# A change to a kernel

A Trainium2 kernel in raw Bass for eight cores. Each change is traced through the code before it is run; then its result is given, and at the end why.

## The inputs

From the reference program:

~~~python
D_MODEL = 1024
BATCH = 1
SEQ = 512
DEPTH = 1
N_META = 16
D_RNN = D_MODEL
N_RNN_BLOCKS = 4
RNN_BLOCK = D_RNN // N_RNN_BLOCKS
CONV_WIDTH = 4
LRU_C = 8.0
POOL_WINDOWS = (2, 4, 8, 16)
N_POOL_GROUPS = len(POOL_WINDOWS)
D_POOL = D_MODEL // 2
POOL_GROUP = D_POOL // N_POOL_GROUPS
N_BRANCH = 2
D_IN_PROJ = 2 * D_RNN + D_POOL + N_BRANCH * D_MODEL
PEER_HEADS = 8
PEER_NKEYS = 128
N_EXPERTS = PEER_NKEYS * PEER_NKEYS
PEER_DK = 256
PEER_HALF = PEER_DK // 2
PEER_TOPK = 16
PEER_TOKENS_PER_STEP = 256
ALPHA = (2.0 * DEPTH) ** 0.25
BETA = (8.0 * DEPTH) ** -0.25
LN_EPS = 1e-5
kernel_name = "hybrid_rglru_pool_peer_deepnorm"
_drawn_inputs = setup_inputs
def setup_inputs(seed: int = 0) -> dict:
    key = jax.random.key(seed)
    ks = jax.random.split(key, 26)
    f32 = jnp.float32
    nrm = lambda k, shape, scale: jax.random.normal(k, shape, f32) * scale
    L = DEPTH
    u_a = jax.random.uniform(ks[11], (L, D_RNN), f32, minval=0.9, maxval=0.999)
    a_base = u_a ** (1.0 / LRU_C)
    return {
        "x": nrm(ks[0], (BATCH, SEQ, D_MODEL), 1.0),
        "meta": nrm(ks[1], (N_META, D_MODEL), 1.0),
        "ln_in_g": 1.0 + nrm(ks[2], (D_MODEL,), 0.02),
        "ln_in_b": nrm(ks[3], (D_MODEL,), 0.02),
        "w_in": nrm(ks[4], (L, D_MODEL, D_IN_PROJ), D_MODEL ** -0.5),
        "conv_w": nrm(ks[5], (L, CONV_WIDTH, D_RNN), CONV_WIDTH ** -0.5),
        "conv_b": nrm(ks[6], (L, D_RNN), 0.01),
        "w_rg": nrm(ks[7], (L, N_RNN_BLOCKS, RNN_BLOCK, RNN_BLOCK), RNN_BLOCK ** -0.5),
        "b_rg": nrm(ks[8], (L, N_RNN_BLOCKS, RNN_BLOCK), 0.01),
        "w_ig": nrm(ks[9], (L, N_RNN_BLOCKS, RNN_BLOCK, RNN_BLOCK), RNN_BLOCK ** -0.5),
        "b_ig": nrm(ks[10], (L, N_RNN_BLOCKS, RNN_BLOCK), 0.01),
        "lru_L": jnp.log(a_base) - jnp.log1p(-a_base),
        "w_proj_a": nrm(ks[12], (L, D_RNN, D_MODEL), D_RNN ** -0.5),
        "pool_w": nrm(ks[13], (L, N_POOL_GROUPS, POOL_GROUP, POOL_GROUP), POOL_GROUP ** -0.5),
        "pool_scale": 1.0 + nrm(ks[14], (L, D_POOL), 0.02),
        "w_proj_b": nrm(ks[15], (L, D_POOL, D_MODEL), D_POOL ** -0.5),
        "w_out": nrm(ks[16], (L, D_MODEL, D_MODEL), BETA * D_MODEL ** -0.5),
        "ln1_g": 1.0 + nrm(ks[17], (L, D_MODEL), 0.02),
        "ln1_b": nrm(ks[18], (L, D_MODEL), 0.02),
        "w_q": nrm(ks[19], (L, D_MODEL, PEER_HEADS * PEER_DK), D_MODEL ** -0.5),
        "sub_keys": nrm(ks[20], (L, PEER_HEADS, 2, PEER_NKEYS, PEER_HALF), PEER_HALF ** -0.5),
        "expert_u": nrm(ks[21], (L, N_EXPERTS, D_MODEL), D_MODEL ** -0.5),
        "expert_v": nrm(ks[22], (L, N_EXPERTS, D_MODEL), BETA),
        "ln2_g": 1.0 + nrm(ks[23], (L, D_MODEL), 0.02),
        "ln2_b": nrm(ks[24], (L, D_MODEL), 0.02),
    }
def setup_inputs(seed=0):
    import zlib
    import numpy as np
    out = dict(_drawn_inputs(seed))
    spreads = {}
    factors = {'b_rg': 46.517, 'b_ig': 35.107, 'pool_scale': 3.332, 'ln2_g': 8.487, 'ln2_b': 8.286}
    for name, (base, spread) in spreads.items():
        noise = np.random.default_rng([zlib.crc32(name.encode()), seed]).standard_normal(out[name].shape)
        drawn = base * np.exp(spread * noise) if base else spread * noise
        out[name] = __import__('jax').numpy.asarray(drawn.astype(out[name].dtype))
    for name, factor in factors.items():
        out[name] = (out[name] * factor).astype(out[name].dtype)
    return out
~~~

## The kernel

This version passes the check below. Parts that the changes do not touch are left out, as marked.

~~~python
from contextlib import ExitStack
import concourse.bass as bass
from concourse import mybir
F32 = mybir.dt.float32
F32R = mybir.dt.float32r
U32 = mybir.dt.uint32
ALU = mybir.AluOpType
ACT = mybir.ActivationFunctionType
AX_X = mybir.AxisListType.X
CORES = 8
P = 128
D = 1024
HD = D // 2
META = 16
N = 512
OWN = N // CORES
SEQ = META + N
C = D // P
CONV = 4
POOL_GROUPS = 4
WINDOWS = (2, 4, 8, 16)
PW = OWN + 16
HEADS = 8
KEYS = 128
TOPK = 16
ROUNDS = HEADS // 2
SLOTS = ROUNDS * TOPK
ALPHA = 2.0 ** 0.25
EPS = 1e-5
LRU_C = 8.0
NEG = -3.0e38
TILES = ((SEQ - OWN, OWN), (0, P), (P, P), (2 * P, P), (3 * P, SEQ - OWN - 3 * P))
NT = len(TILES)
OWN_TILE = 0
SPREAD_TILE = 1
SPLIT_ORDER = (1, 2, 0, 3, 4)
SPAN = (slice(0, 2 * P), slice(2 * P, SEQ))
X_UNITS = [(0, 0), (1, 0), (0, 1), (1, 1)] + [(c, half) for c in range(2, C) for half in range(2)]
X_AT = {unit: u for u, unit in enumerate(X_UNITS)}
CW, CB, BR, BI, LL, PSC, GIN, BIN, MASK = 0, 32, 40, 48, 56, 64, 68, 76, 84
RESETS = N // OWN - 1
NPAR = MASK + RESETS
RING = 16
BUFS = 8
PIECES = ((0,), (1,), (2, 3))
HEAD_COLS = 2 * P
GLA_FILL = (2, 3, 5, C, C, C)
GLB_FILL = (0, 0, 0, 4, 6, C)
RETRIEVE_AT = {6 + TOPK * rd: rd + 1 for rd in range(ROUNDS - 1)}
WARM = (16, 1, 4, 8)
SPLIT_SLOTS = 2
OUT_ORDER = (0, 1, 4, 5, 2, 3, 6, 7)
def logits(fill):
    return [(kind, k) for kind, ends in (("gla", GLA_FILL), ("glb", GLB_FILL))
            for k in range(ends[fill - 1] if fill else 0, ends[fill])]
STREAM = ([("gr", 0), ("gr", 1), ("rnn", 0), ("gr", 2), ("rnn", 1)] + [("gr", k) for k in range(3, C)]
# ... lines 57 to 61 left out
POS = {name: i for i, name in enumerate(STREAM)}
CONSUMED = {}
for _name in STREAM:
    CONSUMED[_name] = 1 + sum((other[0] == "rnn") == (_name[0] == "rnn") for other in STREAM[:POS[_name]])
RNN = [("x", 0), ("x", 1), ("x", 2), ("x", 3), ("g", 0), ("x", 4), ("x", 5), ("g", 1), ("x", 6), ("x", 7),
       ("g", 2), ("g", 3)]
SQUARED = (5, 6, 7)
RNN_AT = {name: m for m, name in enumerate(RNN)}
class Steps:
    def __init__(self, eng, sem):
        self.eng, self.sem, self.n = eng, sem, 0
    def done(self, ins):
        ins.then_inc(self.sem, 1)
        self.n += 1
    def wait(self):
        self.eng.wait_ge(self.sem, self.n)
def layer(nc, xs_d, ln_d, par_d, ident_d, pair_d, sel_d, iota_d, poolw_d, wgr_d, wgl_d, wxp_d, wrnn_d,
          wpa_d, wpb_d, wo_d, wq_d, keys_d, uv_d, out_d):
    def size(shape, dt=F32):
        n = 4
        for s in shape[1:]:
            n *= s
        return (n + 31) // 32 * 32
    top = [(nc.sbuf_base + 63) // 64 * 64]
    def place(name, shape, dt, cursor=top):
        t = nc.alloc_sbuf_tensor_at(name, shape, dt, offset=cursor[0])
        cursor[0] += size(shape)
        assert cursor[0] <= nc.sbuf_usable_end, (name, cursor[0] - nc.sbuf_usable_end)
        return t
    ring = place("ring", [P, RING, D], F32)
    ident = place("ident", [P, P], F32)
    alpha_ident = place("alpha_ident", [P, P], F32)
    pair = place("pair", [P, P], F32)
    sel2 = place("sel2", [P, OWN], F32)
    iota = place("iota", [P, TOPK], F32)
    par = place("par", [P, NPAR], F32)
    halfb = place("halfb", [P, 2 * C], F32)
    lam = place("lam", [P, 12, C], F32)
    stats = place("stats", [P, NT, 12], F32)
    mv = place("mv", [P, NT, 2], F32)
    nmean = place("nmean", [P, 1], F32)
    ssq = place("ssq", [P, 1], F32)
    sdev = place("sdev", [P, NT], F32)
    rstd = place("rstd", [P, NT], F32)
    nstat = place("nstat", [P, 2, 10], F32)
    ln1_rows = place("ln1_rows", [P, P], F32)
    ln1_cols = place("ln1_cols", [P, 2, 2, HD // P], F32)
    ones = place("ones", [P, OWN], F32)
    eps = place("eps", [P, 1], F32)
    htown = place("htown", [P, D], F32)
    ht32 = place("ht32", [P, C, PW], F32)
    gr = place("gr", [P, HD], F32)
    gelt = gr
    mgt = gr
# ... lines 116 to 132 left out
    X = place("X", [P, C, SEQ], F32, r)
    at_a = r[0]
    A = place("A", [P, 4, SEQ], F32, r)
    at_m = [r[0]]
    M = place("M", [P, 4, SEQ], F32, r)
    squares = place("squares", [P, D], F32, [r[0]])
    at_late = [r[0] + 2 * SEQ * 4]
    RT = place("RT", [P, 4, SEQ], F32, r)
    at_later = [r[0] + 2 * SEQ * 4]
    IT = place("IT", [P, 4, SEQ], F32, r)
    pooled = [place(f"pooled{g}", [P, C, OWN], F32, (at_late, at_later)[g // 2]) for g in range(POOL_GROUPS)]
    sums = place("sums", [P, 2, C, PW], F32, [at_a])
    assert 2 * C * PW <= 4 * SEQ and 2 * C * OWN <= 2 * SEQ
    htok = place("htok", [P, NT - 1, D], F32, at_x)
    def tile_rows(t):
        rows = TILES[t][1]
        return htown[0:rows, :] if t == OWN_TILE else htok[0:rows, t - 1, :]
    h32 = place("h32", [P, 2, C, P], F32, at_m)
    assert at_x[0] <= at_a and at_m[0] <= at_a + 8 * SEQ * 4
    def transposed_rows(t):
        rows = TILES[t][1]
        return ht32[:, :, PW - OWN:PW] if t == OWN_TILE else h32[:, (t - 1) % 2, :, 0:rows]
# ... lines 155 to 160 left out
    h1dup = place("h1dup", [P, D], F32, r)
# ... lines 162 to 165 left out
    final = place("final", [P, HD], F32, r)
    xn = place("xn", [P, HD], F32, r)
# ... lines 168 to 193 left out
    with ExitStack() as ctx:
        ps = ctx.enter_context(nc.psum_tensor("ps", [P, 8, 512], F32))
        def sem(name):
            return ctx.enter_context(nc.semaphore(name))
        ring_in = [sem(f"ring_in{s}") for s in range(RING)]
        x_in = [sem(f"x_in{k}") for k in range(NT)]
        ln_in, ln1_in, keys_in, wo_in, ident_in, par_in, const_in, pool_in = (
            sem(s) for s in ("ln_in", "ln1_in", "keys_in", "wo_in", "ident_in", "par_in", "const_in", "pool_in"))
        o_done, h1dup_done, h1dup_ready = sem("o_done"), sem("h1dup_done"), sem("h1dup_ready")
        ones_ready, cols_done, cols_ready, spread = sem("ones_ready"), sem("cols_done"), sem("cols_ready"), sem("spread")
        gain_ready = sem("gain_ready")
        alpha_ready = sem("alpha_ready")
        used = sem("used")
        rnn_hi, rnn_split = sem("rnn_hi"), sem("rnn_split")
        dve_step, act_step = sem("dve_step"), sem("act_step")
        one_ready, nmean_ready = sem("one_ready"), sem("nmean_ready")
        var_ready, sd_ready, h_ready = sem("var_ready"), sem("sd_ready"), sem("h_ready")
        tr_done, rows_act, rows_dve, ht_hi_done, ht_split = (
            sem(s) for s in ("tr_done", "rows_act", "rows_dve", "ht_hi_done", "ht_split"))
        gr_ready, gelt_done, gelt_ready, th_ready = (
# ... lines 214 to 224 left out
        pst_ready, pst_done, nvar_ready, nsd_ready, xn_ready, h1_ready = (
            sem(s) for s in ("pst_ready", "pst_done", "nvar_ready", "nsd_ready", "xn_ready", "h1_ready"))
# ... lines 227 to 234 left out
        X_BANK, RI_BANK = (0, 1), (2, 3, 4)
        TR_BANK = ((6, 7), (2, 3), (4, 5), (2, 3), (4, 5))
        GR_BANK, GELT_BANK, GLA_BANK, GLB_BANK = 7, (7, 5), 6, 7
        XP_BANK, POOLT_BANK, MIXT_BANK, YB_BANK, YA_BANK, O_BANK = 5, 5, 5, 5, 4, 3
        MGT_BANK, PST_BANK, H1T_BANK = (0, 1), (1, 2), (2, 0)
        Q_BANK, QT_BANK, S_BANK, F_BANK = (3, 0, 2), (4, 1, 3), (5, 6, 4), (7, 1)
        COLS_BANK, LN_BANK, DUP_BANK, WARM_BANK = 7, ((6, 7), (3, 0)), (1, 2), 2
        QUARTERS = HD // 2
        def ln1_column(i, k):
            half, j = k // (HD // P), k % (HD // P)
            return ln1_cols[:, half, i, j:j + 1]
        def ring_slot(name):
            return POS[name] % RING
        def ring_full(name):
            return ring_in[ring_slot(name)], 16 * (POS[name] // RING + 1)
        def multiplied(kind):
            return used, max(CONSUMED[name] for name in STREAM if name[0] == kind)
        def rnn_multiplied(m):
            kind, k = RNN[m]
            return (x_done, X_AT[(k, 1)] + 1) if kind == "x" else (ri_done, 8 * k + 8)
        block = ctx.enter_context(nc.Block())
        @block.sync
        def _(sp):
            def source(name):
                kind, k = name
                rows = slice(k * P, (k + 1) * P)
                if kind == "rnn":
                    return wrnn_d[k]
                if kind == "xp":
                    return wxp_d[k]
                if kind[0] == "q":
                    return wq_d[k + sum(len(rounds) * C // 2 for rounds in PIECES[:int(kind[1])])]
                if kind in ("gla", "glb"):
                    return wgl_d["gla glb".split().index(kind), rows]
                return {"gr": wgr_d, "ya": wpa_d, "yb": wpb_d}[kind][rows]
            def stream(names):
                for name in names:
                    i = POS[name]
                    if i >= RING:
                        last = STREAM[i - RING]
                        sp.wait_ge(rnn_split if last[0] == "rnn" else used, CONSUMED[last])
                    sp.dma_start(ring[:, i % RING, :], source(name)).then_inc(ring_in[i % RING], 16)
            def rows_in(k):
                row, rows = TILES[k]
                sp.dma_start(tile_rows(k), xs_d[row:row + rows, :]).then_inc(x_in[k], 16)
            for k in range(3):
                rows_in(k)
            stream(STREAM[:6])
            rows_in(3)
            stream(STREAM[6:7])
            rows_in(4)
            stream(STREAM[7:POS[("xp", 0)]])
            sp.dma_start(poolw[:, :, :], poolw_d).then_inc(pool_in, 16)
            for constant, source_d in ((pair, pair_d), (sel2, sel_d), (iota, iota_d)):
                sp.dma_start(constant[:, :], source_d).then_inc(const_in, 16)
            for half in range(2):
                sp.dma_start(ln1_rows[half * C:(half + 1) * C, :], ln_d[half, 0:D].rearrange("(c d) -> c d", d=P))\
                    .then_inc(ln1_in, 16)
            stream(STREAM[POS[("xp", 0)]:])
            sp.wait_ge(out_ready, 1)
            for half in range(2):
                sp.dma_start(out_d[:, half * HD:(half + 1) * HD], final[half * OWN:(half + 1) * OWN, :])\
                    .then_inc(out_stored, 16)
            sp.wait_ge(out_stored, 32)
        @block.gpsimd
        def _(pool):
            G = nc.gpsimd
            pool.wait_ge(x_done, len(X_UNITS))
            for k in range(C):
                G.dma_start(wo[:, k, :], wo_d[k * P:(k + 1) * P, :]).then_inc(wo_in, 16)
            pool.wait_ge(*rnn_multiplied(len(RNN) - 1))
            for half in range(2):
                G.dma_start(ln_rows[half * OWN:half * OWN + 1, :, :, :].rearrange("p n k d -> p (n k d)"),
                            ln_d[half:half + 1, :]).then_inc(ln_in, 16)
            G.dma_start(keys[:, :, :], keys_d).then_inc(keys_in, 16)
            for j in range(SLOTS):
                if j == 0:
                    pool.wait_ge(idx_ready, 1)
                if j == 1 or j and j % 8 == 0:
                    pool.wait_ge(idx_ready, j // 8 + 2)
                if j >= BUFS:
                    pool.wait_ge(v_used, j - BUFS + 1)
                if j < SLOTS - SPLIT_SLOTS:
                    G.indirect_dma_start(uv[:, j % BUFS, :], None, uv_d,
                                         bass.IndirectOffsetOnAxis(ap=idx[:, j:j + 1], axis=0))\
                        .then_inc(uv_in[j % BUFS], 16)
            rows = uv_d.rearrange("e (h d) -> (e h) d", h=2)
            for half in range(2):
                for i in range(SPLIT_SLOTS):
                    slot = (SLOTS - SPLIT_SLOTS + i) % BUFS
                    G.indirect_dma_start(uv[:, slot, half * D:(half + 1) * D], None, rows,
                                         bass.IndirectOffsetOnAxis(ap=last_idx[:, half, i:i + 1], axis=0))\
                        .then_inc(last_v_in[i] if half else uv_in[slot], 16)
        @block.tensor
        def _(pe):
            mm = nc.tensor.matmul
            def three(out, lhi, llo, rhi, rlo, start, stop):
                mm(out, lhi, rhi, start=start, stop=False)
                mm(out, lhi, rlo, start=False, stop=False)
                return mm(out, llo, rhi, start=False, stop=stop)
            def halves(bank, stationary, tile, start, stop):
                for half in range(2):
                    last = mm(ps[half * OWN:(half + 1) * OWN, bank, :], stationary,
                              tile[:, half * HD:(half + 1) * HD], start=start, stop=stop)
                return last
            def own_product(kind, ks, bank, stationary, total):
                for k in ks:
                    pe.wait_ge(*ring_full((kind, k)))
                    halves(bank, stationary(k), ring[:, ring_slot((kind, k)), :], k == 0, k == total - 1)\
                        .then_inc(used, 1)
            def own_rows(k):
                return ht32[:, k, PW - OWN:PW]
            def logits_of(fill):
                for kind, k in logits(fill):
                    own_product(kind, range(k, k + 1), GLA_BANK if kind == "gla" else GLB_BANK, own_rows, C)
# ... lines 350 to 363 left out
            def square_transposes(banks, src, done, at=0, squares=HD // P, per_bank=2, ready=None):
                for b in range(0, squares, per_bank):
                    if ready is not None:
                        pe.wait_ge(ready, b // per_bank + 1)
                    for j in range(b, min(b + per_bank, squares)):
                        out = ps[:, banks[j // per_bank], j % per_bank * P:(j % per_bank + 1) * P]
                        last = nc.tensor.transpose(out, src[:, at + j * P:at + (j + 1) * P], ident[:, :])
                    last.then_inc(done, 1)
            def keep_warm(times, bank):
                for _ in range(times):
                    nc.tensor.transpose(ps[:, bank, 0:P], ident[:, :], ident[:, :])
# ... lines 375 to 388 left out
            def x_chunk(c):
                x_unit(c, 0)
                x_unit(c, 1)
# ... lines 392 to 436 left out
            pe.wait_ge(ln1_in, 32)
            nc.tensor.transpose(ps[:, COLS_BANK, 0:2 * C], ln1_rows[0:2 * C, :], ident[0:2 * C, 0:2 * C]).then_inc(cols_done, 1)
            for k in range(C):
                name = ("xp", k // 2)
# ... lines 441 to 448 left out
                if k % 2 == 1:
                    last.then_inc(used, 1)
            logits_of(2)
            pe.wait_ge(xp_ready, 1)
# ... lines 453 to 458 left out
            for g in range(POOL_GROUPS):
                last = mm(ps[:, MIXT_BANK, g * OWN:(g + 1) * OWN], poolw[:, g, :], poolt[:, g, :],
                          start=True, stop=True)
            last.then_inc(mixt_done, 1)
            pe.wait_ge(cols_ready, 1)
            logits_of(3)
# ... lines 465 to 478 left out
            def merged_out(j):
                return ps[:, MGT_BANK[j // 2], j % 2 * P:(j % 2 + 1) * P]
# ... lines 481 to 486 left out
            for b in range(2):
                pe.wait_ge(mrg_ready, b + 1)
                for j in (2 * b, 2 * b + 1):
                    last = mm(merged_out(j), tha[:, j * P:(j + 1) * P], ident[:, :], start=False, stop=j % 2 == 1)
                last.then_inc(mgt_done, 1)
            def chunk_of(t):
                def rows(k):
                    at = (k % 4) * P + (k // 4) * OWN
                    return t[:, at:at + OWN]
                return rows
            pe.wait_ge(mgt_act, 1)
            pe.wait_ge(wo_in, 16 * C)
            merged_rows = chunk_of(mgt)
            for k in OUT_ORDER:
                if k == 2:
                    pe.wait_ge(mgt_dve, 1)
                last = halves(O_BANK, merged_rows(k), wo[:, k, :], False, k == OUT_ORDER[-1])
            last.then_inc(o_done, 1)
            def norm_rows(n, i):
                for half in range(2):
                    at = half * OWN
                    last = mm(ps[at:at + OWN, LN_BANK[n][i], :], ones[at:at + 1, :], ln_rows[at:at + 1, n, i, :],
                              start=True, stop=True)
                last.then_inc(spread, 1)
            pe.wait_ge(ln_in, 32)
            pe.wait_ge(ones_ready, 1)
            norm_rows(0, 0)
            keep_warm(WARM[1], S_BANK[0])
            pe.wait_ge(const_in, 48)
            pe.wait_ge(pst_ready, 1)
            mm(ps[:, PST_BANK[0], 0:2], pair[:, :], nstat[:, 0, 0:2], start=True, stop=True).then_inc(pst_done, 1)
            norm_rows(0, 1)
            keep_warm(WARM[2], S_BANK[0])
            square_transposes(H1T_BANK, xn, h1t_done, ready=xn_ready)
            h1_rows = chunk_of(h1t)
            for n, rounds in enumerate(PIECES):
                width, at = HEAD_COLS * len(rounds), HEAD_COLS * rounds[0]
                for k in range(C):
                    per = 2 // len(rounds)
                    if n == 0:
# ... lines 527 to 535 left out
                    if k % per == per - 1:
                        last.then_inc(used, 1)
                pe.wait_ge(q_ready, n + 1)
                if n == 1:
# ... lines 540 to 543 left out
                for i, rd in enumerate(rounds):
                    for p in range(2):
                        for half in range(2):
                            key = (4 * half + 2 * (rd % 2) + p) * KEYS
                            query = (2 * rd + p) * P + half * OWN
                            last = mm(ps[half * OWN:(half + 1) * OWN, S_BANK[n], (2 * i + p) * KEYS:(2 * i + p + 1) * KEYS],
                                      qt[:, query:query + OWN], keys[:, rd // 2, key:key + KEYS], start=True, stop=True)
                last.then_inc(s_ready, 1)
                if n == 0:
                    pe.wait_ge(h1_ready, 1)
                    for half in range(2):
                        own = slice(half * OWN, (half + 1) * OWN)
                        mm(ps[:, DUP_BANK[half], :], pair[own, :], h1[own, :], start=True, stop=True).then_inc(h1dup_done, 1)
            for part, bank in enumerate(F_BANK):
                mm(ps[:, bank, 0:QUARTERS], alpha_ident[:, :], h1[:, part * QUARTERS:(part + 1) * QUARTERS],
# ... lines 559 to 561 left out
            for j in range(SLOTS):
# ... lines 563 to 565 left out
                for part, bank in enumerate(F_BANK):
                    for half in range(2):
                        at = D + half * HD + part * QUARTERS
                        last = mm(ps[half * OWN:(half + 1) * OWN, bank, 0:QUARTERS], diag[:, j % 2, :],
                                  uv[:, j % BUFS, at:at + QUARTERS], start=False, stop=j == SLOTS - 1)
                    if part == 0 and j == SLOTS - 1:
                        last.then_inc(first_done, 1)
                last.then_inc(v_used, 1)
                if SLOTS - 9 < j < SLOTS - 3:
                    keep_warm(WARM[3], WARM_BANK)
            pe.wait_ge(pst_ready, 2)
            mm(ps[:, PST_BANK[1], 0:2], pair[:, :], nstat[:, 1, 0:2], start=True, stop=True).then_inc(pst_done, 1)
        @block.scalar
        def _(act):
            S_ = nc.scalar
            ch = Steps(act, act_step)
            S_.dma_start(ident[:, :], ident_d).then_inc(ident_in, 16)
            S_.dma_start(par[:, :], par_d).then_inc(par_in, 16)
            def deviation(t):
                rows = TILES[t][1]
                act.wait_ge(var_ready, max(t, 1))
                S_.activation(sdev[0:rows, t:t + 1], mv[0:rows, t, 1:2], ACT.Sqrt, bias=eps[0:rows, 0:1]).then_inc(sd_ready, 1)
            def row_spread(t):
                act.wait_ge(x_in[t], 16)
                S_.activation(squares[:, :], tile_rows(t), ACT.Copy, scale=-1.0 / D, accum_out=nmean[:, 0:1])\
                    .then_inc(nmean_ready, 1)
                act.wait_ge(nmean_ready, 1)
                ch.done(S_.activation(squares[:, :], tile_rows(t), ACT.Square, bias=nmean[:, 0:1], accum_out=ssq[:, 0:1]))
                ch.wait()
                S_.activation(sdev[:, t:t + 1], ssq[:, 0:1], ACT.Sqrt, bias=eps[:, 0:1], scale=1.0 / D).then_inc(sd_ready, 1)
            def transposed(t):
                rows = TILES[t][1]
                if t >= 3:
                    act.wait_ge(ht_split, 2 * (SPLIT_ORDER.index(t - 2) + 1))
                act.wait_ge(tr_done, 2 * t + 1)
                for c in range(C // 2):
                    ins = S_.activation(transposed_rows(t)[:, c, :], ps[:, TR_BANK[t][0], c * P:c * P + rows],
                                        ACT.Identity, bias=par[:, BIN + c:BIN + c + 1], scale=par[:, GIN + c:GIN + c + 1])
                ins.then_inc(rows_act, 1)
            def weight_high(m):
                act.wait_ge(*ring_full(("rnn", m)))
                if m >= 2:
                    act.wait_ge(*rnn_multiplied(m - 2))
                S_.activation(whi[:, m % 2, :], ring[:, ring_slot(("rnn", m)), :], ACT.Copy).then_inc(rnn_hi, 1)
            def rows_high(t, parts=range(2)):
                row, rows = TILES[t]
                for b in parts:
                    act.wait_ge((rows_act, rows_dve)[b], t + 1)
                    chunks = slice(b * C // 2, (b + 1) * C // 2)
                    S_.activation(ht_hi[:, chunks, row:row + rows], transposed_rows(t)[:, chunks, :], ACT.Copy)\
                        .then_inc(ht_hi_done, 1)
            def x_out(c, half):
                u, cols = X_AT[(c, half)], SPAN[half]
                act.wait_ge(x_done, u + 1)
                if c >= 2:
                    act.wait_ge(conv_done, c - 1)
                S_.activation(xrp[:, c % 2, CONV - 1 + cols.start:CONV - 1 + cols.stop],
                              ps[:, X_BANK[u % 2], 0:cols.stop - cols.start], ACT.Copy).then_inc(x_evac, 1)
            act.wait_ge(one_ready, 1)
            ch.done(S_.activation(lam[:, 11, 1:2], lam[:, 11, 0:1], ACT.Sqrt))
# ... lines 626 to 651 left out
            ch.wait()
            S_.activation(lam[:, 1, :], lam[:, 0, :], ACT.Exp, scale=-1.0).then_inc(lam_e, 1)
            def xc_high(c):
                act.wait_ge(conv_done, c + 1)
                if c >= 4:
                    act.wait_ge(ri_done, 8 * ((c - 4) // 2) + 8)
                S_.activation(xc_hi[:, c % 4, :], X[:, c, :], ACT.Copy).then_inc(xc_hi_done, 1)
            def gates_out(n, outputs=range(4)):
                if n >= 2:
# ... lines 661 to 671 left out
            def decayed(c):
                act.wait_ge(ri_evac, 8 * (c // 2) + 2 * (c % 2) + 2)
                if c >= 4:
                    act.wait_ge(ya_ready, c - 3)
                four = lam[:, 9, c:c + 1]
                S_.activation(A[:, c % 4, :], RT[:, c % 4, :], ACT.Exp, bias=four, scale=four).then_inc(a_done, 1)
            def decay_tanh(c):
                minus = lam[:, 10, c:c + 1]
                S_.activation(M[:, c % 4, :], RT[:, c % 4, :], ACT.Tanh, bias=minus, scale=minus).then_inc(th_done, 1)
            def squared_decay(c):
                eight, rt = lam[:, 8, c:c + 1], RT[:, c % 4, :]
                act.wait_ge(a_done, c + 1)
                act.wait_ge(th_done, c + 1)
                S_.activation(rt, rt, ACT.Exp, bias=eight, scale=eight).then_inc(a2_done, 1)
            def decay(c):
                decayed(c)
                decay_tanh(c)
                if c not in SQUARED:
                    squared_decay(c)
            def multiplier(c):
                act.wait_ge(mm_done, c + 1)
                S_.activation(M[:, c % 4, :], M[:, c % 4, :], ACT.Sqrt).then_inc(mult_done, 1)
            def mixed_out():
                act.wait_ge(mixt_done, 1)
                for g in range(POOL_GROUPS):
                    S_.activation(mixt[:, g, :], ps[:, MIXT_BANK, g * OWN:(g + 1) * OWN], ACT.Copy,
                                  scale=par[:, PSC + g:PSC + g + 1]).then_inc(mixt_ready, 1)
            x_out(0, 1)
            weight_high(2)
# ... lines 701 to 720 left out
            act.wait_ge(cols_done, 1)
            S_.activation(ln1_cols.rearrange("p h i j -> p (h i j)"), ps[:, COLS_BANK, 0:2 * C], ACT.Copy).then_inc(cols_ready, 1)
            act.wait_ge(*multiplied("xp"))
            S_.activation(xp[:, 0:QUARTERS], ps[:, XP_BANK, 0:QUARTERS], ACT.Copy).then_inc(xp_ready, 1)
            decay(1)
            act.wait_ge(poolt_done, 1)
            S_.activation(poolt[:, :, :].rearrange("p g t -> p (g t)"), ps[:, POOLT_BANK, 0:POOL_GROUPS * OWN],
                          ACT.Copy).then_inc(poolt_ready, 1)
            for c in (4, 5):
                x_out(c, 0)
# ... lines 731 to 761 left out
                multiplier(c)
            act.wait_ge(*multiplied("gla"))
            S_.activation(tha[:, :], ps[:, GLA_BANK, :], ACT.Tanh, scale=0.5).then_inc(th_ready, 1)
            act.wait_ge(*multiplied("glb"))
            S_.activation(thb[:, :], ps[:, GLB_BANK, :], ACT.Tanh, scale=0.5).then_inc(th_ready, 1)
            act.wait_ge(mgt_done, 1)
            S_.activation(mgt[:, 0:QUARTERS], ps[:, MGT_BANK[0], 0:QUARTERS], ACT.Copy, scale=0.5).then_inc(mgt_act, 1)
            def half_deviation(n):
                act.wait_ge(nvar_ready, n + 1)
                S_.activation(nstat[:, n, 7:8], nstat[:, n, 6:7], ACT.Sqrt, bias=eps[:, 0:1]).then_inc(nsd_ready, 1)
            half_deviation(0)
            act.wait_ge(h1t_done, 1)
            for k in (0, 1, 4, 5):
                at = k % 4 * P + k // 4 * OWN
                S_.activation(h1t[:, at:at + OWN], ps[:, H1T_BANK[0], at:at + OWN], ACT.Identity,
                              bias=ln1_column(1, k), scale=ln1_column(0, k)).then_inc(h1t_act, 1)
            for n, rounds in enumerate(PIECES):
                cols = slice(HEAD_COLS * rounds[0], HEAD_COLS * (rounds[-1] + 1))
                width = cols.stop - cols.start
                act.wait_ge(*multiplied(f"q{n}"))
                S_.activation(q[:, cols], ps[:, Q_BANK[n], 0:width], ACT.Copy).then_inc(q_ready, 1)
                act.wait_ge(qt_done, n + 1)
                S_.activation(qt[:, cols], ps[:, QT_BANK[n], 0:width], ACT.Copy).then_inc(qt_ready, 1)
                if n == 0:
                    for half in range(2):
                        act.wait_ge(h1dup_done, half + 1)
                        S_.activation(h1dup[:, half * HD:(half + 1) * HD], ps[:, DUP_BANK[half], :], ACT.Copy, scale=2.0)\
                            .then_inc(h1dup_ready, 1)
            def weights_exp(rd):
                act.wait_ge(ce_ready, rd + 1)
                S_.activation(ce[:, rd, :], ce[:, rd, :], ACT.Exp).then_inc(cexp_done, 1)
            weights_exp(0)
            act.wait_ge(h1_ready, 1)
            act.wait_ge(spread, 3)
            S_.activation(gain[:, :], ps[:, LN_BANK[1][0], :], ACT.Copy).then_inc(gain_ready, 1)
            for j in range(SLOTS):
                if j in RETRIEVE_AT:
# ... lines 799 to 803 left out
        def _(dve):
            V = nc.vector
# ... lines 806 to 811 left out
            def row_stats(t):
                rows = TILES[t][1]
                dve.wait_ge(x_in[t], 16)
                for h in range(2):
                    ch.done(V.bn_stats(stats[0:rows, t, 6 * h:6 * h + 6], tile_rows(t)[:, h * HD:(h + 1) * HD]))
                ch.wait()
                V.bn_aggr(mv[0:rows, t, :], stats[0:rows, t, :]).then_inc(var_ready, 1)
            def row_norm(t):
                rows, row = TILES[t][1], tile_rows(t)
                dve.wait_ge(sd_ready, t + 1)
                ch.done(V.reciprocal(rstd[0:rows, t:t + 1], sdev[0:rows, t:t + 1]))
                ch.wait()
                if t == SPREAD_TILE:
                    dve.wait_ge(nmean_ready, 1)
                    centred = V.tensor_scalar(row, row, nmean[:, 0:1], rstd[0:rows, t:t + 1], ALU.add, ALU.mult)
                else:
                    dve.wait_ge(var_ready, max(t, 1))
                    centred = V.tensor_scalar(row, row, mv[0:rows, t, 0:1], rstd[0:rows, t:t + 1], ALU.subtract, ALU.mult)
                centred.then_inc(h_ready, 1)
            def weight_low(m):
                dve.wait_ge(rnn_hi, m + 1)
                V.tensor_tensor(wlo[:, m % 2, :], ring[:, ring_slot(("rnn", m)), :], whi[:, m % 2, :].bitcast(F32),
                                ALU.subtract).then_inc(rnn_split, 1)
            def rows_low(t):
                row, rows = TILES[t]
                for b in range(2):
                    dve.wait_ge(ht_hi_done, 2 * SPLIT_ORDER.index(t) + b + 1)
                    chunks = slice(b * C // 2, (b + 1) * C // 2)
                    V.tensor_tensor(ht_lo[:, chunks, row:row + rows], transposed_rows(t)[:, chunks, :],
                                    ht_hi[:, chunks, row:row + rows].bitcast(F32), ALU.subtract).then_inc(ht_split, 1)
            def transposed(t):
                rows = TILES[t][1]
                dve.wait_ge(tr_done, 2 * t + 2)
                for c in range(C // 2, C):
                    ins = V.tensor_scalar(transposed_rows(t)[:, c, :],
                                          ps[:, TR_BANK[t][1], (c - C // 2) * P:(c - C // 2) * P + rows],
                                          par[:, GIN + c:GIN + c + 1], par[:, BIN + c:BIN + c + 1], ALU.mult, ALU.add)
                ins.then_inc(rows_dve, 1)
# ... lines 850 to 871 left out
            dve.wait_ge(ident_in, 16)
            V.tensor_scalar(alpha_ident[:, :], ident[:, :], ALPHA, None, ALU.mult).then_inc(alpha_ready, 1)
            dve.wait_ge(rows_act, NT + 1)
            before, own = ht32, ht32[:, :, PW - OWN:]
# ... lines 876 to 910 left out
            def conv(c):
                dve.wait_ge(x_evac, X_AT[(c, 1)] + 1)
                x, y = xrp[:, c % 2, :], X[:, c, :]
                halo = x[:, OWN:OWN + RESETS * OWN].rearrange("p (m t) -> p m t", t=OWN)[:, :, 0:CONV - 1]
                ch.done(V.tensor_tensor(halo, halo, cut.unsqueeze(2).to_broadcast([P, RESETS, CONV - 1]), ALU.mult))
                ch.wait()
                w = [par[:, CW + CONV * c + k:CW + CONV * c + k + 1] for k in range(CONV)]
                ch.done(V.tensor_scalar(y, x[:, CONV - 1:], w[CONV - 1], par[:, CB + c:CB + c + 1],
                                        ALU.mult, ALU.add))
                for k in range(CONV - 2, -1, -1):
                    ch.wait()
                    ins = V.scalar_tensor_tensor(y, x[:, k:k + SEQ], w[k], y, ALU.mult, ALU.add)
                    if k:
                        ch.done(ins)
                    else:
                        ins.then_inc(conv_done, 1)
            def xc_low(c):
                dve.wait_ge(xc_hi_done, c + 1)
                V.tensor_tensor(xc_lo[:, c % 4, :], X[:, c, :], xc_hi[:, c % 4, :].bitcast(F32), ALU.subtract)\
                    .then_inc(xc_split, 1)
            def gated_input(c):
                dve.wait_ge(ri_evac, 8 * (c // 2) + 4 + 2 * (c % 2) + 2)
                dve.wait_ge(xc_split, c + 1)
                V.scalar_tensor_tensor(X[:, c, :], IT[:, c % 4, :], 1.0, X[:, c, :], ALU.add, ALU.mult)\
                    .then_inc(gi_done, 1)
            def squared_multiplier(c):
                if c in SQUARED:
                    dve.wait_ge(a_done, c + 1)
                    dve.wait_ge(th_done, c + 1)
                    ch.done(V.tensor_tensor(RT[:, c % 4, :], A[:, c % 4, :], A[:, c % 4, :], ALU.mult))
                    ch.wait()
                else:
                    dve.wait_ge(a2_done, c + 1)
                starts = A[:, c % 4, 0:N].rearrange("p (m t) -> p m t", t=OWN)[:, 1:1 + RESETS, 0:1]
                ch.done(V.tensor_tensor(starts, starts, cut.unsqueeze(2), ALU.mult))
                V.scalar_tensor_tensor(M[:, c % 4, :], RT[:, c % 4, :], 1.0, M[:, c % 4, :], ALU.add, ALU.mult)\
                    .then_inc(mm_done, 1)
            def recurrence(c):
                dve.wait_ge(mult_done, c + 1)
                dve.wait_ge(gi_done, c + 1)
                ch.done(V.tensor_tensor(X[:, c, :], X[:, c, :], M[:, c % 4, :], ALU.mult))
                ch.wait()
                ch.done(V.tensor_tensor_scan(M[:, c % 4, :], A[:, c % 4, :], X[:, c, :], 0.0, ALU.mult, ALU.add))
                ch.wait()
                dve.wait_ge(gelt_ready, 2)
                at = (c % 4) * P + (c // 4) * OWN
                V.scalar_tensor_tensor(yat[:, c, :], M[:, c % 4, SEQ - OWN:SEQ], 0.5, gelt[:, at:at + OWN], ALU.mult,
                                       ALU.mult)\
                    .then_inc(ya_ready, 1)
# ... lines 960 to 973 left out
                weight_low(3 * n + 5)
                for c in (2 * n, 2 * n + 1):
                    gated_input(c)
                weight_low(3 * n + 6)
                xc_low(2 * n + 2)
                xc_low(2 * n + 3)
                for c in (2 * n, 2 * n + 1):
                    squared_multiplier(c)
            recurrence(0)
            recurrence(1)
            conv(6)
            weight_low(10)
            conv(7)
            weight_low(11)
            xc_low(6)
            xc_low(7)
            recurrence(2)
            recurrence(3)
            for c in (4, 5):
# ... lines 993 to 1001 left out
            dve.wait_ge(*multiplied("yb"))
            V.scalar_tensor_tensor(thb[:, :], thb[:, :], 1.0, ps[:, YB_BANK, :], ALU.add, ALU.mult).then_inc(thb_ready, 1)
            dve.wait_ge(*multiplied("ya"))
            for half in range(2):
                cols = slice(half * QUARTERS, (half + 1) * QUARTERS)
                V.scalar_tensor_tensor(tha[:, cols], tha[:, cols], 1.0, ps[:, YA_BANK, cols], ALU.add, ALU.mult)\
                    .then_inc(mrg_ready, 1)
            dve.wait_ge(mgt_done, 2)
            V.tensor_scalar(mgt[:, QUARTERS:], ps[:, MGT_BANK[1], 0:QUARTERS], 0.5, None, ALU.mult).then_inc(mgt_dve, 1)
            def whole_stats(n):
                st = nstat[:, n, :]
                ch.wait()
                V.bn_aggr(st[:, 0:2], stats[:, n, 0:6 * (n + 1)]).then_inc(pst_ready, 1)
                dve.wait_ge(pst_done, n + 1)
                ch.done(V.tensor_tensor(st[:, 4:5], st[:, 0:1], ps[:, PST_BANK[n], 0:1], ALU.subtract))
                ch.wait()
                V.scalar_tensor_tensor(st[:, 6:7], st[:, 4:5], st[:, 4:5], ps[:, PST_BANK[n], 1:2], ALU.mult, ALU.add)\
                    .then_inc(nvar_ready, 1)
                ch.done(V.tensor_copy(st[:, 2:3], ps[:, PST_BANK[n], 0:1]))
            def inverse_deviation(n):
                dve.wait_ge(nsd_ready, n + 1)
                ch.done(V.reciprocal(nstat[:, n, 8:9], nstat[:, n, 7:8]))
                ch.wait()
            dve.wait_ge(o_done, 1)
            ch.done(V.bn_stats(stats[:, 0, 0:6], ps[:, O_BANK, :]))
            whole_stats(0)
            inverse_deviation(0)
            for half in range(2):
                cols = slice(half * QUARTERS, (half + 1) * QUARTERS)
                V.tensor_scalar(xn[:, cols], ps[:, O_BANK, cols], nstat[:, 0, 2:3], nstat[:, 0, 8:9],
                                ALU.subtract, ALU.mult).then_inc(xn_ready, 1)
            dve.wait_ge(cols_ready, 1)
            dve.wait_ge(h1t_done, 2)
            for k in (2, 3, 6, 7):
                at = k % 4 * P + k // 4 * OWN
                V.tensor_scalar(h1t[:, at:at + OWN], ps[:, H1T_BANK[1], at - QUARTERS:at - QUARTERS + OWN],
                                ln1_column(0, k), ln1_column(1, k), ALU.mult, ALU.add).then_inc(h1t_dve, 1)
            dve.wait_ge(spread, 2)
            dve.wait_ge(xn_ready, 2)
            ch.done(V.tensor_tensor(h1[:, :], xn[:, :], ps[:, LN_BANK[0][0], :], ALU.mult))
            ch.wait()
            V.tensor_tensor(h1[:, :], h1[:, :], ps[:, LN_BANK[0][1], :], ALU.add).then_inc(h1_ready, 1)
            def decode(rd, at, bits):
                n = 1 << bits
                skip = 1 if rd == 0 and at == 0 else 0
# ... lines 1047 to 1073 left out
                V.scalar_tensor_tensor(idx[:, rd * TOPK + at + skip:rd * TOPK + at + 8], kk[:, 0, skip:], float(KEYS),
                                       kk[:, 1, skip:], ALU.mult, ALU.add).then_inc(idx_ready, 1)
            def sums_of_pairs(out, n):
                return V.tensor_tensor(out.rearrange("p (a b) -> p a b", b=n),
                                       sv[:, 0, 0:n].unsqueeze(2).to_broadcast([P, n, n]),
                                       sv[:, 1, 0:n].unsqueeze(1).to_broadcast([P, n, n]), ALU.add)
            def retrieve(rd):
# ... lines 1081 to 1120 left out
                ch.done(V.max_index(ci[:, 8:16], cv[:, 8:16], comb2[:, :]))
                V.tensor_scalar(ce[:, rd, :], cv[:, :], cv[:, 0:1], None, ALU.subtract).then_inc(ce_ready, 1)
                ch.wait()
                decode(rd, 8, 4)
            def weigh(rd):
                dve.wait_ge(cexp_done, rd + 1)
                ch.done(V.tensor_reduce(wsum[:, rd, 0:1], ce[:, rd, :], AX_X, ALU.add))
                ch.wait()
                ch.done(V.reciprocal(wsum[:, rd, 1:2], wsum[:, rd, 0:1]))
                ch.wait()
                ch.done(V.tensor_scalar(wts[:, rd * TOPK:(rd + 1) * TOPK], ce[:, rd, :], wsum[:, rd, 1:2], None,
                                        ALU.mult))
                ch.wait()
            def hidden(j):
                dve.wait_ge(uv_in[j % BUFS], 16 * (j // BUFS + 1))
                if j:
                    dve.wait_ge(z_ready, j)
                V.tensor_tensor_reduce(junk[:, :], h1dup[:, :], uv[:, j % BUFS, 0:D], 1.0, 0.0, ALU.mult, ALU.add,
                                       z[:, j:j + 1]).then_inc(z_ready, 1)
            def diagonal(j):
                dve.wait_ge(gz_ready, j + 1)
                if j >= 2:
                    dve.wait_ge(v_used, j - 1)
                V.tensor_scalar(diag[:, j % 2, :], sel2[:, :], gz[:, j:j + 1], wts[:, j:j + 1], ALU.mult, ALU.mult)\
                    .then_inc(diag_ready, 1)
            dve.wait_ge(const_in, 48)
            retrieve(0)
            weigh(0)
# ... lines 1149 to 1151 left out
                    retrieve(RETRIEVE_AT[j])
                    weigh(RETRIEVE_AT[j])
                hidden(j)
                if 0 < j < SLOTS - 1:
                    diagonal(j - 1)
                if j == SLOTS - 2:
                    diagonal(j)
            diagonal(SLOTS - 1)
            dve.wait_ge(first_done, 1)
            ch.done(V.bn_stats(stats[:, 1, 0:6], ps[:, F_BANK[0], 0:QUARTERS]))
            dve.wait_ge(v_used, SLOTS)
            ch.done(V.bn_stats(stats[:, 1, 6:12], ps[:, F_BANK[1], 0:QUARTERS]))
            whole_stats(1)
            dve.wait_ge(gain_ready, 1)
            dve.wait_ge(spread, 4)
            ch.wait()
            for part, bank in enumerate(F_BANK):
                cols = slice(part * QUARTERS, (part + 1) * QUARTERS)
                ch.done(V.scalar_tensor_tensor(final[:, cols], ps[:, bank, 0:QUARTERS], nstat[:, 1, 2:3],
                                               gain[:, cols], ALU.subtract, ALU.mult))
            inverse_deviation(1)
            V.scalar_tensor_tensor(final[:, :], final[:, :], nstat[:, 1, 8:9], ps[:, LN_BANK[1][1], :],
                                   ALU.mult, ALU.add).then_inc(out_ready, 1)
def kernel(x, meta, ln_in_g, ln_in_b, w_in, conv_w, conv_b, w_rg, b_rg, w_ig, b_ig, lru_L,
           w_proj_a, pool_w, pool_scale, w_proj_b, w_out, ln1_g, ln1_b, w_q, sub_keys,
           expert_u, expert_v, ln2_g, ln2_b):
    import numpy as np
    import concourse.bacc as bacc
    from concourse.bass_utils import run_bass_kernel_spmd
    nc = bacc.Bacc("TRN2", target_bir_lowering=False, num_devices=1)
    def columns(v):
        return np.asarray(v).reshape(-1, P).T
    def stationary(w):
        w = np.asarray(w)
        k, n = w.shape
        return w.reshape(k // P, P, n // P, P).transpose(2, 1, 0, 3).reshape(n // P, P, k)
    def query_tiles(rounds):
        heads = np.asarray(w_q)[0].reshape(C, P, 2, ROUNDS, HEAD_COLS)[:, :, :, list(rounds)]
        per = 2 // len(rounds)
        return heads.reshape(C // per, per, P, D // per).transpose(0, 2, 1, 3).reshape(C // per, P, D)
# ... lines 1192 to 1201 left out
    shared = {
# ... lines 1203 to 1206 left out
        "sel_d": np.tile(np.eye(OWN, dtype=np.float32), (2, 1)),
        "iota_d": np.tile(np.arange(TOPK, dtype=np.float32), (P, 1)),
# ... lines 1209 to 1223 left out
    for core in range(CORES):
        rows = META + OWN * (core + 1)
        padding = np.zeros((SEQ - rows, D), seq.dtype)
        cut = (np.arange(1, RESETS + 1) * OWN > SEQ - rows).astype(np.float32)
        in_maps.append({"xs_d": np.concatenate([padding, seq[:rows]]),
                        "par_d": np.ascontiguousarray(np.concatenate([params, np.tile(cut, (P, 1))], axis=1)),
                        **shared})
    def give(name):
        a = in_maps[0][name]
        return nc.dram_tensor(name, a.shape, mybir.dt.from_np(a.dtype), kind="ExternalInput").ap()
    names = ("xs_d", "ln_d", "par_d", "ident_d", "pair_d", "sel_d", "iota_d", "poolw_d", "wgr_d", "wgl_d",
             "wxp_d", "wrnn_d", "wpa_d", "wpb_d", "wo_d", "wq_d", "keys_d", "uv_d")
    out = nc.dram_tensor("out_d", (OWN, D), F32, kind="ExternalOutput")
# ... lines 1237 to 1240 left out
~~~

## The check

Each version is built for the chip and then run in the instruction-level simulator with its race detector on. The run must end, and the outputs must be finite and agree with the reference within bounds. A version can fail by a data race, a semaphore race, a deadlock, NaN or inf, wrong values, a read of memory that it has not written, or a refusal by the build. The simulator fills memory that was never written with NaN and refuses most reads of bytes that still belong to an earlier tile.

## Change 1, to the kernel above

~~~diff
--- before.py
+++ after.py
@@ -103,7 +103,7 @@
     ssq = place("ssq", [P, 1], F32)
     sdev = place("sdev", [P, NT], F32)
     rstd = place("rstd", [P, NT], F32)
-    nstat = place("nstat", [P, 2, 10], F32)
+    nstat = place("nstat", [P, 2, 4], F32)
     ln1_rows = place("ln1_rows", [P, P], F32)
     ln1_cols = place("ln1_cols", [P, 2, 2, HD // P], F32)
     ones = place("ones", [P, OWN], F32)
@@ -201,7 +201,7 @@
             sem(s) for s in ("ln_in", "ln1_in", "keys_in", "wo_in", "ident_in", "par_in", "const_in", "pool_in"))
         o_done, h1dup_done, h1dup_ready = sem("o_done"), sem("h1dup_done"), sem("h1dup_ready")
         ones_ready, cols_done, cols_ready, spread = sem("ones_ready"), sem("cols_done"), sem("cols_ready"), sem("spread")
-        gain_ready = sem("gain_ready")
+        gain_ready, pair_ready = sem("gain_ready"), sem("pair_ready")
         alpha_ready = sem("alpha_ready")
         used = sem("used")
         rnn_hi, rnn_split = sem("rnn_hi"), sem("rnn_split")
@@ -502,6 +502,12 @@
                     pe.wait_ge(mgt_dve, 1)
                 last = halves(O_BANK, merged_rows(k), wo[:, k, :], False, k == OUT_ORDER[-1])
             last.then_inc(o_done, 1)
+            def collected(n, part):
+                for half in range(2):
+                    own, at = slice(half * OWN, (half + 1) * OWN), (2 * part + half) * 6
+                    last = mm(ps[:, PST_BANK[n], at:at + 6], pair[own, :], stats[own, n, 6 * part:6 * part + 6],
+                              start=True, stop=True)
+                return last
             def norm_rows(n, i):
                 for half in range(2):
                     at = half * OWN
@@ -513,8 +519,9 @@
             norm_rows(0, 0)
             keep_warm(WARM[1], S_BANK[0])
             pe.wait_ge(const_in, 48)
+            pe.wait_ge(pair_ready, 1)
             pe.wait_ge(pst_ready, 1)
-            mm(ps[:, PST_BANK[0], 0:2], pair[:, :], nstat[:, 0, 0:2], start=True, stop=True).then_inc(pst_done, 1)
+            collected(0, 0).then_inc(pst_done, 1)
             norm_rows(0, 1)
             keep_warm(WARM[2], S_BANK[0])
             square_transposes(H1T_BANK, xn, h1t_done, ready=xn_ready)
@@ -574,7 +581,9 @@
                 if SLOTS - 9 < j < SLOTS - 3:
                     keep_warm(WARM[3], WARM_BANK)
             pe.wait_ge(pst_ready, 2)
-            mm(ps[:, PST_BANK[1], 0:2], pair[:, :], nstat[:, 1, 0:2], start=True, stop=True).then_inc(pst_done, 1)
+            collected(1, 0)
+            pe.wait_ge(pst_ready, 3)
+            collected(1, 1).then_inc(pst_done, 1)
         @block.scalar
         def _(act):
             S_ = nc.scalar
@@ -768,7 +777,7 @@
             S_.activation(mgt[:, 0:QUARTERS], ps[:, MGT_BANK[0], 0:QUARTERS], ACT.Copy, scale=0.5).then_inc(mgt_act, 1)
             def half_deviation(n):
                 act.wait_ge(nvar_ready, n + 1)
-                S_.activation(nstat[:, n, 7:8], nstat[:, n, 6:7], ACT.Sqrt, bias=eps[:, 0:1]).then_inc(nsd_ready, 1)
+                S_.activation(nstat[:, n, 2:3], nstat[:, n, 1:2], ACT.Sqrt, bias=eps[:, 0:1]).then_inc(nsd_ready, 1)
             half_deviation(0)
             act.wait_ge(h1t_done, 1)
             for k in (0, 1, 4, 5):
@@ -785,7 +794,7 @@
                 if n == 0:
                     for half in range(2):
                         act.wait_ge(h1dup_done, half + 1)
-                        S_.activation(h1dup[:, half * HD:(half + 1) * HD], ps[:, DUP_BANK[half], :], ACT.Copy, scale=2.0)\
+                        S_.activation(h1dup[:, half * HD:(half + 1) * HD], ps[:, DUP_BANK[half], :], ACT.Copy)\
                             .then_inc(h1dup_ready, 1)
             def weights_exp(rd):
                 act.wait_ge(ce_ready, rd + 1)
@@ -980,6 +989,8 @@
                 for c in (2 * n, 2 * n + 1):
                     squared_multiplier(c)
             recurrence(0)
+            dve.wait_ge(const_in, 48)
+            V.tensor_scalar(pair[:, :], pair[:, :], 2.0, None, ALU.mult).then_inc(pair_ready, 1)
             recurrence(1)
             conv(6)
             weight_low(10)
@@ -1009,26 +1020,19 @@
             dve.wait_ge(mgt_done, 2)
             V.tensor_scalar(mgt[:, QUARTERS:], ps[:, MGT_BANK[1], 0:QUARTERS], 0.5, None, ALU.mult).then_inc(mgt_dve, 1)
             def whole_stats(n):
-                st = nstat[:, n, :]
-                ch.wait()
-                V.bn_aggr(st[:, 0:2], stats[:, n, 0:6 * (n + 1)]).then_inc(pst_ready, 1)
                 dve.wait_ge(pst_done, n + 1)
-                ch.done(V.tensor_tensor(st[:, 4:5], st[:, 0:1], ps[:, PST_BANK[n], 0:1], ALU.subtract))
-                ch.wait()
-                V.scalar_tensor_tensor(st[:, 6:7], st[:, 4:5], st[:, 4:5], ps[:, PST_BANK[n], 1:2], ALU.mult, ALU.add)\
-                    .then_inc(nvar_ready, 1)
-                ch.done(V.tensor_copy(st[:, 2:3], ps[:, PST_BANK[n], 0:1]))
+                V.bn_aggr(nstat[:, n, 0:2], ps[:, PST_BANK[n], 0:12 * (n + 1)]).then_inc(nvar_ready, 1)
             def inverse_deviation(n):
                 dve.wait_ge(nsd_ready, n + 1)
-                ch.done(V.reciprocal(nstat[:, n, 8:9], nstat[:, n, 7:8]))
+                ch.done(V.reciprocal(nstat[:, n, 3:4], nstat[:, n, 2:3]))
                 ch.wait()
             dve.wait_ge(o_done, 1)
-            ch.done(V.bn_stats(stats[:, 0, 0:6], ps[:, O_BANK, :]))
+            V.bn_stats(stats[:, 0, 0:6], ps[:, O_BANK, :]).then_inc(pst_ready, 1)
             whole_stats(0)
             inverse_deviation(0)
             for half in range(2):
                 cols = slice(half * QUARTERS, (half + 1) * QUARTERS)
-                V.tensor_scalar(xn[:, cols], ps[:, O_BANK, cols], nstat[:, 0, 2:3], nstat[:, 0, 8:9],
+                V.tensor_scalar(xn[:, cols], ps[:, O_BANK, cols], nstat[:, 0, 0:1], nstat[:, 0, 3:4],
                                 ALU.subtract, ALU.mult).then_inc(xn_ready, 1)
             dve.wait_ge(cols_ready, 1)
             dve.wait_ge(h1t_done, 2)
@@ -1158,19 +1162,19 @@
                     diagonal(j)
             diagonal(SLOTS - 1)
             dve.wait_ge(first_done, 1)
-            ch.done(V.bn_stats(stats[:, 1, 0:6], ps[:, F_BANK[0], 0:QUARTERS]))
+            V.bn_stats(stats[:, 1, 0:6], ps[:, F_BANK[0], 0:QUARTERS]).then_inc(pst_ready, 1)
             dve.wait_ge(v_used, SLOTS)
-            ch.done(V.bn_stats(stats[:, 1, 6:12], ps[:, F_BANK[1], 0:QUARTERS]))
+            V.bn_stats(stats[:, 1, 6:12], ps[:, F_BANK[1], 0:QUARTERS]).then_inc(pst_ready, 1)
             whole_stats(1)
             dve.wait_ge(gain_ready, 1)
             dve.wait_ge(spread, 4)
-            ch.wait()
+            dve.wait_ge(nvar_ready, 2)
             for part, bank in enumerate(F_BANK):
                 cols = slice(part * QUARTERS, (part + 1) * QUARTERS)
-                ch.done(V.scalar_tensor_tensor(final[:, cols], ps[:, bank, 0:QUARTERS], nstat[:, 1, 2:3],
+                ch.done(V.scalar_tensor_tensor(final[:, cols], ps[:, bank, 0:QUARTERS], nstat[:, 1, 0:1],
                                                gain[:, cols], ALU.subtract, ALU.mult))
             inverse_deviation(1)
-            V.scalar_tensor_tensor(final[:, :], final[:, :], nstat[:, 1, 8:9], ps[:, LN_BANK[1][1], :],
+            V.scalar_tensor_tensor(final[:, :], final[:, :], nstat[:, 1, 3:4], ps[:, LN_BANK[1][1], :],
                                    ALU.mult, ALU.add).then_inc(out_ready, 1)
 def kernel(x, meta, ln_in_g, ln_in_b, w_in, conv_w, conv_b, w_rg, b_rg, w_ig, b_ig, lru_L,
            w_proj_a, pool_w, pool_scale, w_proj_b, w_out, ln1_g, ln1_b, w_q, sub_keys,
~~~

### Trace

1. The hunks in order.
- `nstat` shrinks from `[P, 2, 10]` to `[P, 2, 4]`.
- Semaphore `pair_ready` is added.
- PE gains `collected(n, part)`: pairs of K=64 matmuls from `stats` into `PST_BANK[n]`, 6 columns each.
- PE waits `pair_ready`, then runs `collected(0, 0)`. At the end it runs `collected(1, 0)`, waits `pst_ready` 3, and runs `collected(1, 1)`.
- ACT `half_deviation` moves to nstat columns 1 and 2. The `h1dup` copy loses `scale=2.0`.
- DVE waits `const_in` 48 after `recurrence(0)` and doubles `pair` in place.
- `whole_stats` becomes one `bn_aggr` from PSUM. `bn_stats` increments `pst_ready`. The reads of mean and reciprocal move to columns 0 and 3, and a `ch.wait()` becomes `dve.wait_ge(nvar_ready, 2)`.

2. Columns of `nstat`: `bn_aggr` writes 0:2 (mean, variance). ACT reads 1:2 and writes 2:3. The reciprocal reads 2:3 and writes 3:4. Later scalars use 0:1 and 3:4. All lie inside width 4, and no printed line still names columns 4 to 8. The allocator rounds to 32 bytes, so 96 bytes becomes 32 and space only shrinks.

3. Value of `pair`. The old code multiplied `pair[:, :]` by per-half means to form the row mean, and it copied `pair[own, :]` times `h1[own, :]` with `scale=2.0`. Both fit entries of 0.5 where `p % 64 == m % 64`; its host construction is in the omitted part of `kernel`. Doubling gives 1.0, so `h1dup` needs no scale, and that scale is gone. The collecting products copy each half's six statistics to both partition halves. The printed uses of `pair` are these products alone.

4. Could the DVE wait on `const_in` 48 deadlock? SP issues the three constant DMAs just before `stream(STREAM[POS[("xp", 0)]:])`. ACT evacuates `xp` after `multiplied("xp")`, and this precedes `decay(1)`. DVE's printed loop ends with `squared_multiplier(c)` for its pair, including c=1, before `recurrence(0)`, and c=1 waits `a2_done` 2, which `decay(1)` supplies. When DVE reaches the new wait, `xp` has therefore been loaded, and SP had already issued the constants. Nothing behind the wait is needed. Closed by `dve.wait_ge(a2_done, c + 1)`.

5. Is the in-place doubling raced? Three DMAs add 16 each, and only the full 48 passes, so the load has landed. PE's first printed read is behind `pe.wait_ge(pair_ready, 1)`. The later `h1dup` and `collected(1, ...)` reads follow on the same queue. `recurrence(1)` does not touch `pair`. The doubling runs once, so it cannot become 4.0 between uses.

6. Trip n=0. DVE waits `o_done` 1, `bn_stats` writes `stats[:, 0, 0:6]`, and `pst_ready` becomes 1 on completion. PE passes and writes bank 1 columns 0:6 from partitions 0:64 and 6:12 from 64:128. The second carries `pst_done` to 1. DVE waits 1 and reads `0:12`. Every read column is written. The count fields are copied by 1.0, and two equal groups of 512 values give the row's mean and population variance, as the old formula did.

7. Bank 1 before and after. It held `MGT_BANK[1]`, read by DVE before `mgt_dve`, and PE waited `mgt_dve` 1 at k=2. After `pst_done`, PE writes banks 7 (`norm_rows(0, 1)`), 5 (warm) and 2/0 (transposes). `DUP_BANK[0]` is bank 1 but waits `h1_ready`, behind `bn_aggr` through the `nvar_ready`, `nsd_ready` and `xn` chain. No engine meets DVE's read there.

8. Both matmuls of `collected` have `start=True` in one bank. By the Trainium skill's PSUM page the second clears written bits, not data. Neither group is continued, so columns 0:6 keep their values. For n=1 the four single-instruction groups land at 0, 6, 12 and 18, and `bn_aggr` reads 0:24 in full.

9. Row tiles. `pair[own, :]` starts at partition 0, then at 64, with K=64, and both outputs cover all 128 partitions of one bank. The same page says two TensorE writes from different row tiles into one bank × quadrant can raise a collision, with the error at four or more columns; here there are six. Nothing is placed between the two instructions. `h1dup` uses a different bank per half, and `norm_rows` goes to different output quadrants, so those lines do not share this shape. This is a real chip hazard. Whether the check's detector models two instructions of one PE queue as unordered is not shown. The tensor page says MATMULs start and complete in program order, so a detector built on queue order would accept them. This stays the open risk.

10. Trip n=1. The first `bn_stats` raises `pst_ready` to 2, after `first_done` closed bank 7. DVE then waits `v_used` 64, and the second raises it to 3. PE, behind its last expert product, writes bank 2 columns 0:12 after 2 and 12:24 after 3. The last matmul raises `pst_done` to 2. Bank 2 was last written by PE warm transposes; Q and `h1dup` readers finished before the expert products could begin. F banks are 7 and 1, so PE does not touch what DVE reads. `stats[:, 1, :]` held early row statistics, whose aggregation is long complete.

11. Same-engine read after write on DVE. `xn` reads `nstat[:, 0, 0:1]` after `nsd_ready` 1, which ACT gives only after `nvar_ready` 1, incremented by the `bn_aggr` itself. `final` reads `nstat[:, 1, 0:1]` behind `dve.wait_ge(nvar_ready, 2)`. Column 3 is followed by `ch.wait()` in `inverse_deviation`, which also covers the `final` writes counted by `ch.done`. The removed `ch.wait()` calls guarded `bn_stats` results, now read only by PE through `pst_ready`, and the removed `tensor_copy`.

12. Semaphore counts. `pst_ready` has only DVE as producer, values 1 to 3, with waits 1, 2, 3. `pst_done` has PE, values 1 and 2. `nvar_ready` keeps 1 and 2. `ch.n` drops with each removed `ch.done`, since the helper counts both sides. `bn_aggr` has one tensor input, in PSUM, fp32, which VectorE may read; its output is in SBUF. Matmul inputs are SBUF fp32.

13. Weighing: values, counts and waits close. The riskiest new access is the pair of row-tile writes in one PST bank. It rests on PE program order for the check, while the chip page warns of a collision, so a bank conflict is the main alternative. The new PSUM read itself is closed by `dve.wait_ge(pst_done, n + 1)`. The forecast is a pass, with a reserve for that bank rule.

Verdict before the run: it passes the check (chance of passing: 72 in 100).

### Result

The version failed with a data race.

~~~text
PsumBankConflict: PSUM bank conflict (core 0): PE WRITE(ps) and the earlier PE WRITE(ps) both use PSUM bank 1, partitions 0-31, and nothing orders them: the earlier instruction is PE instruction #783 and engine PE is only synchronized with PE instructions through #779. PSUM collision: two Tensor Engine matmuls from different row tiles (stationary operands at SBUF partitions 0 and 64, tiling mode 64x128) write the same PSUM bank quadrant (partitions 0-127 and 0-127) without ordering. The PE array runs different row tiles of one tiling mode concurrently; on trn2 this is NRT error 1004 (PSUM_COLLISION) at 4 or more fp32 columns per matmul and silently wrong sums at 1-2 columns.
Prior Instruction I-1486 :  PE Matmult wait:S[pst_ready]>=1 out=[dt.float32@ps_set+512:[[4096, 128], [1, 6]]] in=[dt.float32@stats_58_set:[[60, 64], [1, 6]], dt.float32@pair_52_set:[[128, 64], [1, 128]]] start_tensor_calc=True stop_tensor_calc=True tile_size=(64, 128) tile_position=(0, 0) 
Current Instruction I-1487 :  PE Matmult out=[dt.float32@ps_set+518:[[4096, 128], [1, 6]]] in=[dt.float32@stats_58_set+3840:[[60, 64], [1, 6]], dt.float32@pair_52_set+8192:[[128, 64], [1, 128]]] start_tensor_calc=True stop_tensor_calc=True tile_size=(64, 128) tile_position=(64, 0)  update:S[pst_done]++1
~~~

## Trying a fix

Step 9 found it: I-1486 and I-1487 are `collected(0, 0)`'s half products, row tiles 0 and 64, both writing PSUM bank 1. Repair needs completion waits between halves and, in bank 2, between `collected(1, 0)` and `collected(1, 1)`; `pst_ready` 3 orders only DVE.

~~~diff
--- before.py
+++ after.py
@@ -202,5 +202,5 @@
         o_done, h1dup_done, h1dup_ready = sem("o_done"), sem("h1dup_done"), sem("h1dup_ready")
         ones_ready, cols_done, cols_ready, spread = sem("ones_ready"), sem("cols_done"), sem("cols_ready"), sem("spread")
-        gain_ready, pair_ready = sem("gain_ready"), sem("pair_ready")
+        gain_ready, pair_ready, row_tile_step = sem("gain_ready"), sem("pair_ready"), sem("row_tile_step")
         alpha_ready = sem("alpha_ready")
         used = sem("used")
@@ -503,4 +503,5 @@
                 last = halves(O_BANK, merged_rows(k), wo[:, k, :], False, k == OUT_ORDER[-1])
             last.then_inc(o_done, 1)
+            row_tiles = Steps(pe, row_tile_step)
             def collected(n, part):
                 for half in range(2):
@@ -508,4 +509,7 @@
                     last = mm(ps[:, PST_BANK[n], at:at + 6], pair[own, :], stats[own, n, 6 * part:6 * part + 6],
                               start=True, stop=True)
+                    if half == 0:
+                        row_tiles.done(last)
+                        row_tiles.wait()
                 return last
             def norm_rows(n, i):
@@ -582,5 +586,6 @@
                     keep_warm(WARM[3], WARM_BANK)
             pe.wait_ge(pst_ready, 2)
-            collected(1, 0)
+            row_tiles.done(collected(1, 0))
+            row_tiles.wait()
             pe.wait_ge(pst_ready, 3)
             collected(1, 1).then_inc(pst_done, 1)
~~~

Each product increments `row_tile_step` on completion and PE waits before the next row tile writes the same bank, so the counts run 1 to 4 with one producer. Every wait is for work already issued, so no deadlock arises. `pst_done` keeps its values 1 and 2. The remaining risk is a fault hidden behind the first: `bn_aggr` reading PSUM, the replaced DVE waits, or a use of `pair` in left-out lines. A pass is likely. Chance of passing: 85 in 100.

The patched version passed the check.

Not each product increments `row_tile_step`, as the text of the try says: of the six, the lower half of each call and the upper half of `collected(1, 0)` do, and the last products of `collected(0, 0)` and `collected(1, 1)` increment `pst_done`. The run accepts the added waits and shows no second fault; the patched version was not run on a chip. The patch cures the fault: one wait parts the halves of each `collected` call and another parts the two calls in bank 2, with none to spare. It keeps the doubled `pair` and the direct `bn_aggr`, and gives up the overlap of the row tiles. No run tested the wait between the calls alone.

## Why change 1 failed

The deciding rule is in the Trainium skill's PSUM page: matmuls of different row tiles of one tiling mode run concurrently and may not write one bank × quadrant unless software orders them; disjoint columns do not help. Before the change, a single product with `pair[:, :]` contracted all 128 partitions, so the statistics product had no second row tile. On a chip the six columns per matmul are enough for error 1004 by that page.

The trace in hindsight. Step 9 found the exact pair of writes, the six columns and the page's warning, and kept them as the open risk, but leaned on queue order for the check: "a detector built on queue order would accept them". The PSUM page makes row tiles of one tiling mode in one bank × quadrant the exception to that reliance. The slice `pair[own, :]` for both halves against an output of `ps[:, PST_BANK[n], ...]`, with nothing between, was enough to forecast the bank conflict. Step 8 judged the same two matmuls only by written bits, which was right but not the deciding rule. Step 13 ranked the two row-tile writes as the main risk and still forecast a pass.

Step 4 holds. Step 10 traced the four products of n=1 and their columns, but missed that `collected(1, 0)` ends on the upper row tile and `collected(1, 1)` begins on the lower one in the same bank; the `pst_ready` 3 between them waits for DVE and not for the earlier matmul. The patched version orders that place too. Step 10 also has a slip that does not bear on the result: it says that `stats[:, 1, :]` held early row statistics. Tile 1 is `SPREAD_TILE`, whose normalization takes its mean from `nmean`, and the waits `max(t, 1)` on `var_ready` leave no count for a `row_stats(1)`. The printed lines therefore point to no earlier statistics in that row. Step 11 has another that does not bear on it: one of the removed `ch.wait()` calls guarded the difference in `st[:, 4:5]`, which the change also removes.

To carry over. When matmuls use different row tiles of one tiling mode, as when a full-height product is split into operands that start at partitions 0 and 64, check whether their outputs share a PSUM bank and quadrant. If they do, put a wait for the earlier one's completion or an explicit drain between them, or give the outputs different banks or quadrants; queue order on TensorE and disjoint columns do not separate row tiles.
